# A change to a kernel

A Trainium2 kernel in raw Bass. Each change is traced through the code before it is run; then its result is given, and at the end why.

## The inputs

From the reference program:

~~~python
D_MODEL = 1024
BATCH = 1
SEQ = 512
DEPTH = 2
HEAD_DIM = 64
Q_BLOCK = 128
ROPE_THETA = 10000.0
NORM_EPS = 1e-6
FOX_HEADS = 6
FOX_WIDTH = FOX_HEADS * HEAD_DIM
FORGET_BIAS_LO = 1.0
FORGET_BIAS_HI = 4.0
DIL_HEADS = 6
DIL_WIDTH = DIL_HEADS * HEAD_DIM
DIL_PAIRS = ((128, 1), (512, 4), (2048, 16))
DIL_BLOCK = 128
MLA_HEADS = 4
MLA_Q_RANK = 256
MLA_KV_RANK = 256
MLA_NOPE_DIM = 64
MLA_ROPE_DIM = 32
MLA_V_DIM = 64
MLA_WIDTH = MLA_HEADS * MLA_V_DIM
N_BRANCHES = 3
IN_SIZES = (FOX_WIDTH, FOX_WIDTH, FOX_WIDTH, FOX_HEADS,
            DIL_WIDTH, DIL_WIDTH, DIL_WIDTH,
            MLA_Q_RANK, MLA_KV_RANK, MLA_ROPE_DIM,
            N_BRANCHES * D_MODEL)
IN_WIDTH = sum(IN_SIZES)
D_FF = 2816
N_EXPERTS = 8
TOP_K = 2
D_FF_EXPERT = 1408
N_DENSE = (DEPTH + 1) // 2
N_MOE = DEPTH // 2
PLE_DIM = 256
MAX_POS_OFFSET = 1024
kernel_name = "hybrid_fox_dilated_mla_moe_trunk"
~~~

The reference program's inputs, by name, type and shape:

~~~text
x: float32 [1, 512, 1024]
p: float32 [2, 1, 512, 256]
positions: int32 [1, 512]
mix_norm: float32 [2, 1024]
w_in: float32 [2, 1024, 5926]
b_forget: float32 [2, 6]
mla_q_norm: float32 [2, 256]
mla_kv_norm: float32 [2, 256]
w_uq: float32 [2, 256, 384]
w_ukv: float32 [2, 256, 512]
w_br_fox: float32 [2, 384, 1024]
w_br_dil: float32 [2, 384, 1024]
w_br_mla: float32 [2, 256, 1024]
w_out: float32 [2, 1024, 1024]
ffn_norm: float32 [2, 1024]
w_ffn_gate: float32 [1, 1024, 2816]
w_ffn_up: float32 [1, 1024, 2816]
w_ffn_down: float32 [1, 2816, 1024]
w_router: float32 [1, 1024, 8]
w_exp_gate: float32 [1, 8, 1024, 1408]
w_exp_up: float32 [1, 8, 1024, 1408]
w_exp_down: float32 [1, 8, 1408, 1024]
ple_norm: float32 [2, 1024]
w_ple_gate: float32 [2, 1024, 1024]
w_ple_proj: float32 [2, 256, 1024]
final_norm: float32 [1024]
~~~

## The kernel

This version passes the check below. Parts that the changes do not touch are left out, as marked.

~~~python
from contextlib import ExitStack, contextmanager
import numpy as np
import concourse.bass as bass
from concourse import mybir
F32 = mybir.dt.float32
F32R = mybir.dt.float32r
I32 = mybir.dt.int32
U32 = mybir.dt.uint32
ALU = mybir.AluOpType
ACT = mybir.ActivationFunctionType
P = 128
D = 1024
T = 512
DEPTH = 2
HD = 64
KC = D // P
# ... lines 17 to 22 left out
RANK = 256
# ... lines 24 to 42 left out
C_CKV = C_CQ + RANK
C_KR = C_CKV + RANK
C_GATES = C_KR + ROPE_M
K_IDENT, K_ONES, K_ROTD, K_ROTM = 0, P, 2 * P, 3 * P
K_BIAS = 4 * P
K_FREQ = K_BIAS + 2 * T
K_EPS, K_HALFPI = K_FREQ + 2, K_FREQ + 3
K_IOTA = K_FREQ + 4
K_BEFORE = K_IOTA + EXPERTS
# ... lines 52 to 58 stand in the diff
PI_C = float(np.float32(TWO_PI - PI_A - PI_B))
SIN_MAX = 3.1415925
ROUND_MAGIC = 1.5 * 2.0**23
DIL_PAIRS = ((128, 1), (512, 4), (2048, 16))
def constant_table():
    c = np.zeros((P, K_COLS), np.float32)
    c[:, K_IDENT:K_IDENT + P] = np.eye(P)
    c[:, K_ONES:K_ONES + P] = 1.0
    for base, width, half in ((0, HD, HD // 2), (HD, HD, HD // 2)):
# ... lines 68 to 85 left out
    c[:, K_HALFPI] = np.pi / 2
# ... lines 87 to 90 left out
class Tally:
    def __init__(self, sem, start=CREDIT):
        self.sem, self.base, self.k = sem, start, 0
    def add(self, n=1):
        self.k += n
    def inc(self):
        self.k += 1
        return 1
    def next(self, n=1):
        self.k += n
        return self.base + self.k
    def now(self, back=0):
        return self.base + (self.k - back)
class Tallies:
# ... lines 105 to 110 stand in the diff
        self.negd_landed = Tally(s["negd_landed"], 0)
        self.out_landed = Tally(s["out_landed"], 0)
        self.unit_done = Tally(s["unit_done"])
        self.x_turns = Tally(s["x_turns"])
        self.v_turns = Tally(s["v_turns"])
        self.p_turns = Tally(s["p_turns"])
        self.out_turns = Tally(s["out_turns"])
        self.norm_mm = Tally(s["norm_mm"])
        self.rot_done = Tally(s["rot_done"])
# ... lines 120 to 134 left out
        self.act_step = Tally(s["act_step"])
# ... lines 136 to 150 left out
        self.dve_step = Tally(s["dve_step"])
        self.raw_zeroed = Tally(s["raw_zeroed"])
        self.x_turned = Tally(s["x_turned"])
        self.ang_ready = Tally(s["ang_ready"])
        self.hf_ready = Tally(s["hf_ready"])
        self.hlo_ready = Tally(s["hlo_ready"])
        self.q_ready = Tally(s["q_ready"])
        self.rope_ready = Tally(s["rope_ready"])
# ... lines 159 to 214 left out
def build_trunk(nc, a, out):
    with ExitStack() as ctx:
# ... lines 217 to 228 left out
        const = sb("const", [P, K_COLS])
        gains = sb("gains", [P, 3 * DEPTH + 1, KC])
        gains_r = sb("gains_r", [P, 2 * DEPTH, RANK // P])
        b_forget = sb("b_forget", [FOX_HEADS, DEPTH])
        cos_d, sin_d = sb("cos_d", [P, T]), sb("sin_d", [P, T])
        cos_m, sin_m = sb("cos_m", [P, T]), sb("sin_m", [P, T])
        tmp = sb("tmp", [P, 4, T])
# ... lines 236 to 259 left out
        cq_raw = at("cq_raw", [P, 2, T], F32, at1)
        cn_hi = at("cn_hi", [P, 2, T], F32R, at1 + 4096)
        cn_lo = at("cn_lo", [P, 2, T], F32R, at1 + 8192)
        ckv_raw = at("ckv_raw", [P, 2, T], F32, at1 + 12288)
# ... lines 264 to 285 left out
        trig = at("trig", [P, 4, T], F32, at0 + 2048)
        ident = const[:, K_IDENT:K_IDENT + P]
        ones = const[:, K_ONES:K_ONES + P]
        rot_d = const[:, K_ROTD:K_ROTD + P]
        rot_m = const[0:QK_M, K_ROTM:K_ROTM + QK_M]
        ps = ctx.enter_context(nc.psum_tensor("ps", [P, 8, T], F32))
        def sem(name):
            return ctx.enter_context(nc.semaphore(name))
        w_landed0 = sem("w_landed0")
        w_landed1 = sem("w_landed1")
        e_landed0 = sem("e_landed0")
        e_landed1 = sem("e_landed1")
        e_landed2 = sem("e_landed2")
# ... lines 299 to 304 stand in the diff
        negd_landed = sem("negd_landed")
        out_landed = sem("out_landed")
        unit_done = sem("unit_done")
        x_turns = sem("x_turns")
        v_turns = sem("v_turns")
        p_turns = sem("p_turns")
        out_turns = sem("out_turns")
        norm_mm = sem("norm_mm")
        rot_done = sem("rot_done")
# ... lines 314 to 330 left out
        act_step = sem("act_step")
# ... lines 332 to 346 left out
        dve_step = sem("dve_step")
        raw_zeroed = sem("raw_zeroed")
        x_turned = sem("x_turned")
        ang_ready = sem("ang_ready")
        hf_ready = sem("hf_ready")
        hlo_ready = sem("hlo_ready")
        q_ready = sem("q_ready")
        rope_ready = sem("rope_ready")
# ... lines 355 to 380 left out
        cw_ready = sem("cw_ready")
        y_taken = sem("y_taken")
        y32_ready = sem("y32_ready")
        ylo_ready = sem("ylo_ready")
        moe_step = sem("moe_step")
        expert_act_ready = sem("expert_act_ready")
        tokens_added = sem("tokens_added")
        moe_done = sem("moe_done")
        lo_done = sem("lo_done")
# ... lines 390 to 396 stand in the diff
            rank_done=rank_done, htok_turned=htok_turned, gathered=gathered, sel_turned=sel_turned,
            cw_done=cw_done, y_turned=y_turned, scattered=scattered, hthi_ready=hthi_ready,
            hgeven_ready=hgeven_ready, yhi_ready=yhi_ready, hi_done=hi_done, act_step=act_step,
            sq_ready=sq_ready, root_ready=root_ready, hn_ready=hn_ready, raw_ready=raw_ready,
            k_ready=k_ready, sig_ready=sig_ready, mhi_ready=mhi_ready, ahi_ready=ahi_ready,
            exp_done=exp_done, pt_even=pt_even, ohi_ready=ohi_ready, fz_ready=fz_ready,
            phi_ready=phi_ready, pp_ready=pp_ready, share_ready=share_ready, dve_step=dve_step,
            raw_zeroed=raw_zeroed, x_turned=x_turned, ang_ready=ang_ready, hf_ready=hf_ready,
            hlo_ready=hlo_ready, q_ready=q_ready, rope_ready=rope_ready, v_ready=v_ready,
# ... lines 406 to 417 left out
        def rows(w, chunks):
            return w.rearrange("(c p) n -> p c n", c=chunks)
        block = ctx.enter_context(nc.Block())
        @block.sync
        def _(sp):
            t = Tallies(sems)
            loads = Tally(lo_done)
            landed = [t.w_landed0, t.w_landed1]
            slot = [0]
            def load(src, chunks, width):
                s = slot[0]
                sp.wait_ge(lo_done, loads.now(back=1))
                dst = w_raw[:, s, 0:chunks * width].rearrange("p (c n) -> p c n", c=chunks)
                sp.dma_start(dst, src).then_inc(landed[s].sem, 16)
                loads.add()
                slot[0] = 1 - s
            e_loads = Tally(expert_unit_done, RING)
            e_landed = [t.e_landed0, t.e_landed1, t.e_landed2, t.e_landed3, t.e_landed4, t.e_landed5]
            def load_expert(s, src, chunks, free=1):
                if free:
                    sp.wait_ge(expert_unit_done, e_loads.now(back=RING - free))
                sp.dma_start(ring[s][:, 0:chunks * P].rearrange("p (c n) -> p c n", c=chunks), src).then_inc(e_landed[s].sem, 16)
                e_loads.add()
# ... lines 441 to 447 stand in the diff
                for l in range(DEPTH):
                    for n, name in enumerate(("mix_norm", "ffn_norm", "ple_norm")):
                        sp.dma_start(gains[:, 3 * l + n, :], a[name][l].rearrange("(c p) -> p c", p=P)).then_inc(setup_landed, 16)
                    for n, name in enumerate(("mla_q_norm", "mla_kv_norm")):
                        sp.dma_start(gains_r[:, 2 * l + n, :], a[name][l].rearrange("(c p) -> p c", p=P)).then_inc(setup_landed, 16)
                sp.dma_start(gains[:, 3 * DEPTH, :], a["final_norm"].rearrange("(c p) -> p c", p=P)).then_inc(setup_landed, 16)
                sp.dma_start(b_forget[:], a["b_forget"].rearrange("l h -> h l")).then_inc(setup_landed, 16)
            sp.wait_ge(raw_zeroed, t.raw_zeroed.next())
            for l in range(DEPTH):
                w_in = a["w_in"][l]
                with turns(sp, 3, {loads: 2}) as j:
# ... lines 459 to 463 left out
                with turns(sp, 3, {loads: 2}) as j:
# ... lines 465 to 472 left out
                with turns(sp, KC, {loads: 4}) as m:
# ... lines 474 to 477 left out
                    sp.wait_ge(lo_done, loads.now(back=1))
                    at_chunk = 0
                    for n, src in branches:
                        dst = w_raw[:, s, at_chunk * P:(at_chunk + n) * P].rearrange("p (c n) -> p c n", c=n)
                        sp.dma_start(dst, src).then_inc(landed[s].sem, 16)
# ... lines 483 to 485 left out
                with turns(sp, KC // 2, {loads: 2}) as m:
                    for s in range(2):
                        load(cols(a["w_out"][l], KC, m * 2 * P + s * P), KC, P)
                sp.dma_start(p_tok[:], a["p"][l, 0].rearrange("(b p) d -> p b d", p=P)).then_inc(p_landed, 16)
                def expert(gate_w, up_w, down_w, col0=0):
                    with turns(sp, FB, {loads: 2}) as f:
                        load(cols(gate_w, KC, col0 + f * P), KC, P)
                        load(cols(up_w, KC, col0 + f * P), KC, P)
                    with turns(sp, KC // 2, {loads: 2}) as m:
# ... lines 495 to 505 left out
                if l % 2:
                    sp.wait_ge(tops_ready, t.tops_ready.next())
                    with turns(sp, ROUNDS, {e_loads: EXPERTS * EXPERT_UNITS}) as r:
                        with sp.If(sp.value_load(tops[0:1, bass.ds(r, 1)]) > 0):
                            with turns(sp, EXPERTS, {e_loads: EXPERT_UNITS}) as e:
                                pick = lambda w: w[l // 2, bass.ds(e, 1)].rearrange("o k n -> (o k) n")
                                gate_w, up_w, down_w = pick(a["w_exp_gate"]), pick(a["w_exp_up"]), pick(a["w_exp_down"])
                                with turns(sp, FB // 3, {e_loads: RING}) as f:
# ... lines 514 to 521 left out
                with turns(sp, KC // 2, {loads: 2}) as m:
                    for s in range(2):
                        load(cols(a["w_ple_gate"][l], KC, m * 2 * P + s * P), KC, P)
            for b in range(TB):
                sp.wait_ge(out_ready, t.out_ready.next(2))
                sp.dma_start(out[0, b * P:(b + 1) * P, :], x_tok[:, b, :]).then_inc(out_landed, 16)
            sp.wait_ge(out_landed, 16 * TB)
        @block.gpsimd
        def _(pool):
# ... lines 531 to 543 left out
            def attention(pairs, n_rows):
                pool.wait_ge(q_ready, t.q_ready.now())
                pool.wait_ge(k_ready, t.k_ready.now())
                pool.wait_ge(rope_ready, t.rope_ready.now())
# ... lines 548 to 562 left out
            for l in range(DEPTH):
# ... lines 564 to 575 left out
                t.rope_ready.add(6), t.v_ready.add(3), t.qrow_ready.add()
# ... lines 577 to 581 left out
                t.rope_ready.add(1 + MLA_HEADS), t.v_ready.add(4), t.k_ready.add(4)
# ... lines 583 to 600 left out
        def _(pe):
# ... lines 602 to 604 left out
            pe.nop().then_inc(x_turns, CREDIT)
# ... lines 606 to 624 left out
            def product(dst, s, cols, hi, lo, first=True, last=True):
                n, width = len(cols), dst.shape[0]
                for i, (c, k) in enumerate(cols):
                    wh, wl = w_hi[:, s, c:c + width], w_lo[:, s, c:c + width]
                    nc.tensor.matmul(dst, wh, hi[:, k, :], start=(first and i == 0), stop=False)
                    nc.tensor.matmul(dst, wh, lo[:, k, :], start=False, stop=False)
                    matmul = nc.tensor.matmul(dst, wl, hi[:, k, :], start=False, stop=(last and i == n - 1))
# ... lines 632 to 639 left out
            def first_units(banks, width=P):
                units = [next_unit() for _ in banks]
                for k in range(KC):
                    pe.wait_ge(hlo_ready, t.hlo_ready.next())
                    for bank, unit in zip(banks, units):
                        last = product(ps[:, bank, :], unit, [(k * width, k)], h_hi, h_lo, first=(k == 0), last=(k == KC - 1))
                        if k == KC - 1:
                            last.then_inc(unit_done, t.unit_done.inc())
            def norm_sums(chunks, bank=7):
                for k in range(chunks):
                    pe.wait_ge(sq_ready, t.sq_ready.next())
                    nc.tensor.matmul(ps[:, bank, :], ones, sq[:, k % 2, :], start=(k == 0), stop=(k == chunks - 1)).then_inc(norm_mm, t.norm_mm.inc())
            def turn(dst_bank, src):
                for b in range(TB):
                    last = nc.tensor.transpose(ps[:, dst_bank, b * P:(b + 1) * P], src[:, b * P:(b + 1) * P], ident)
# ... lines 655 to 667 left out
            def attention(pairs, n_rows):
# ... lines 669 to 711 left out
                    t.olo_ready.add()
                pe.wait_ge(rope_ready, t.rope_ready.now())
                pe.wait_ge(q_ready, t.q_ready.now())
                pe.wait_ge(k_ready, t.k_ready.now())
                scores(0, 0)
                with turns(pe, pairs - 1, {t.q_staged: 4, t.v_staged: 4, t.s_taken: 8, t.s_done: 8, t.p_ready: 8, t.pt_even: 4,
                                           t.pt_odd: 4, t.t_done: 8, t.pv_done: 2, t.olo_ready: 1}) as j:
                    pair(j, False)
                pair(pairs - 1, True)
# ... lines 721 to 727 stand in the diff
                for b in range(TB):
                    last = nc.tensor.transpose(ps[:, k % 2, b * P:(b + 1) * P], x_tok[:, b, k * P:(k + 1) * P], ident)
                last.then_inc(x_turns, t.x_turns.inc())
                t.x_turned.add()
            pe.wait_ge(x_turned, t.x_turned.now())
            for l in range(DEPTH):
                norm_sums(KC)
                pe.wait_ge(q_ready, t.q_ready.now())
                pe.wait_ge(k_ready, t.k_ready.now())
# ... lines 737 to 754 left out
                with turns(pe, 3, {t.lo_done: 2, t.unit_done: 2, t.raw_ready: 2, t.rot_done: 2, t.rope_ready: 2}):
# ... lines 756 to 758 left out
                    for s in range(2):
                        pe.wait_ge(raw_ready, t.raw_ready.next())
                        pe.wait_ge(rope_ready, t.rope_ready.now(back=s))
                        nc.tensor.matmul(ps[:, 2 + s, :], rot_d, tmp[:, s, :], start=True, stop=True).then_inc(rot_done, t.rot_done.inc())
                        t.rope_ready.add()
                pe.wait_ge(rope_ready, t.rope_ready.now())
                v_blocks(3)
                pe.wait_ge(v_ready, t.v_ready.now())
                pe.wait_ge(qrow_ready, t.qrow_ready.next())
# ... lines 768 to 777 stand in the diff
                    last = product(ps[0:QK_M, hd, :], s, [(k * MLA_HEADS * QK_M + hd * QK_M, k) for k in range(2)], cn_hi, cn_lo)
                last.then_inc(unit_done, t.unit_done.inc())
                for hd in range(MLA_HEADS):
                    pe.wait_ge(raw_ready, t.raw_ready.next())
# ... lines 782 to 788 stand in the diff
                    last = product(ps[:, hd, :], s, [(k * MLA_HEADS * P + hd * P, k) for k in range(2)], cn_hi, cn_lo)
                last.then_inc(unit_done, t.unit_done.inc())
                pe.wait_ge(rope_ready, t.rope_ready.now())
                for hd in range(MLA_HEADS):
                    pe.wait_ge(raw_ready, t.raw_ready.next())
                    if hd >= 2:
                        pe.wait_ge(v_ready, t.v_ready.now(back=1))
                    turn(4 + hd % 2, tmp[:, hd % 2, :]).then_inc(v_turns, t.v_turns.inc())
                    t.v_ready.add()
# ... lines 798 to 800 left out
                with turns(pe, KC, {t.lo_done: 4, t.unit_done: 4, t.sig_ready: 3, t.mlo_ready: 1}):
# ... lines 802 to 807 left out
                    for b, (c0, c1) in enumerate(((0, 3), (3, 6), (6, 8))):
# ... lines 809 to 821 left out
                norm_sums(KC)
# ... lines 823 to 850 left out
                def turn_h():
                    for bank in range(2 * TB):
                        for k in range(KC // 2):
                            last = nc.tensor.transpose(ps[:, bank, k * P:(k + 1) * P],
                                                       h_hi[:, bank % 2 * (KC // 2) + k, bank // 2 * P:(bank // 2 + 1) * P].bitcast(F32), ident)
                        last.then_inc(htok_turned, t.htok_turned.inc())
                    for bank in range(2 * TB):
                        pe.wait_ge(hthi_ready, t.hthi_ready.next())
                        for k in range(KC // 2):
                            last = nc.tensor.transpose(ps[:, bank, k * P:(k + 1) * P],
                                                       h_lo[:, bank % 2 * (KC // 2) + k, bank // 2 * P:(bank // 2 + 1) * P].bitcast(F32), ident)
                        last.then_inc(htok_turned, t.htok_turned.inc())
                    pe.wait_ge(htlo_ready, t.htlo_ready.next(2 * TB))
                def expert_product(s, chunks, acts):
                    e_landed[s].add(16)
                    pe.wait_ge(e_landed[s].sem, e_landed[s].now())
                    for k in range(chunks):
                        last = nc.tensor.matmul(ps[:, s, 0:CAP], ring[s][:, k * P:(k + 1) * P], acts[:, k, :],
                                                start=(k == 0), stop=(k == chunks - 1))
# ... lines 870 to 880 left out
                def turn_outputs(half):
                    pe.wait_ge(y_taken, t.y_taken.now(back=0 if half else 2))
                    for tile, (j0, _) in enumerate(SLOT_TILES):
# ... lines 884 to 889 left out
                def gathered_expert():
                    pe.wait_ge(sel_ready, t.sel_ready.next())
                    for tile, (j0, _) in enumerate(SLOT_TILES):
# ... lines 893 to 896 left out
                    for pair in range(KC // 2):
                        taken = t.hgodd_ready if pair % 2 else t.hgeven_ready
                        pe.wait_ge(taken.sem, taken.now())
                        for k in (2 * pair, 2 * pair + 1):
                            for i, part in enumerate((h_hi, h_lo)):
# ... lines 902 to 911 left out
                    for tile, (j0, _) in enumerate(SLOT_TILES):
# ... lines 913 to 928 left out
                    for m in range(KC):
# ... lines 930 to 932 left out
                        for tile, (_, r0) in enumerate(SLOT_TILES):
# ... lines 934 to 942 left out
                else:
# ... lines 944 to 953 left out
                    for b in range(TB):
                        for before_b in range(b + 1):
                            lhs = const[:, K_BEFORE:K_BEFORE + P] if before_b == b else ones
# ... lines 957 to 975 left out
                norm_sums(KC)
# ... lines 977 to 995 left out
            norm_sums(KC)
# ... lines 997 to 1005 left out
        def _(act):
            t = Tallies(sems)
            act.nop().then_inc(hi_done, CREDIT)
            act.nop().then_inc(act_step, CREDIT)
# ... lines 1010 to 1027 left out
            act.nop().then_inc(silu_ready, CREDIT)
            act.nop().then_inc(selt_ready, CREDIT)
            landed = [t.w_landed0, t.w_landed1]
            slot = [0]
            A = nc.scalar.activation
            def split_hi(dmas=1):
                s = slot[0]
                landed[s].add(16 * dmas)
                act.wait_ge(landed[s].sem, landed[s].now())
# ... lines 1037 to 1049 stand in the diff
                    A(hi[:, k, :], tmp[:, 2 + k % 2, :], ACT.Copy).then_inc(hn_ready, t.hn_ready.inc())
            def v_blocks(units):
                for j in range(units):
                    split_hi()
                    act.wait_ge(unit_done, t.unit_done.next())
                    act.wait_ge(v_turns, t.v_turns.now(back=min(j, 1)))
                    A(tmp[:, j % 2, :], ps[:, j % 2, :], ACT.Copy).then_inc(raw_ready, t.raw_ready.inc())
                    t.v_turns.add()
            def attention(pairs, pair0):
                def exponentials(s, blocks=range(TB)):
                    if blocks[0] == 0:
                        act.wait_ge(neg_ready, t.neg_ready.next())
                    for qb in blocks:
                        n = (qb + 1) * P
                        A(probs[:, s, qb, 0:n], probs[:, s, qb, 0:n], ACT.Exp, bias=sneg[:, s, qb:qb + 1],
                                 accum_out=ssum[:, s, qb:qb + 1]).then_inc(exp_done, t.exp_done.inc())
                def even_block(kb):
# ... lines 1067 to 1069 left out
                    A(pt[:, o:o + n], ps[:, 4, 0:n], ACT.Copy).then_inc(pt_even, t.pt_even.inc())
# ... lines 1071 to 1073 left out
                def pair(j, last):
# ... lines 1075 to 1079 left out
                    if not last:
                        exponentials(0, (0, 1))
                    even_block(2)
                    if not last:
                        exponentials(0, (2, 3))
                    act.wait_ge(pv_done, t.pv_done.now())
                    A(o_hi[:, pair0 + j, :], ps[:, 6, :], ACT.Copy).then_inc(ohi_ready, t.ohi_ready.inc())
                exponentials(0)
                with turns(act, pairs - 1, {t.neg_ready: 2, t.exp_done: 8, t.t_done: 8, t.pv_done: 2, t.pt_even: 4,
# ... lines 1089 to 1107 stand in the diff
                    split_hi()
                    act.wait_ge(unit_done, t.unit_done.next())
                    A(k_all[0:HD, j * 2, :], ps[0:HD, 1, :], ACT.Copy)
                    A(k_all[0:HD, j * 2 + 1, :], ps[HD:P, 1, :], ACT.Copy).then_inc(k_ready, t.k_ready.inc())
                split_hi()
                t.unit_done.add()
                act.wait_ge(fz_taken, t.fz_taken.next())
                A(scan_t[:, 1, :], scan_t[:, 0, :], ACT.Abs).then_inc(act_step, t.act_step.inc())
                act.wait_ge(act_step, t.act_step.now())
                A(scan_t[:, 2, :], scan_t[:, 1, :], ACT.Exp, scale=-1.0).then_inc(act_step, t.act_step.inc())
                act.wait_ge(act_step, t.act_step.now())
                A(scan_t[:, 3, :], scan_t[:, 2, :], ACT.Ln, bias=1.0).then_inc(fz_ready, t.fz_ready.inc())
                v_blocks(3)
                attention(3, 0)
                with turns(act, 3, {t.hi_done: 2, t.w_landed0: 16, t.w_landed1: 16, t.unit_done: 2, t.raw_ready: 2, t.rope_ready: 2}):
                    for s in range(2):
                        split_hi()
                        act.wait_ge(unit_done, t.unit_done.next())
                        act.wait_ge(rope_ready, t.rope_ready.now(back=s))
                        A(tmp[:, s, :], ps[:, s, :], ACT.Copy, scale=HD**-0.5 if s == 0 else 1.0).then_inc(raw_ready, t.raw_ready.inc())
                    t.rope_ready.add(2)
                act.wait_ge(rope_ready, t.rope_ready.now())
                v_blocks(3)
                attention(3, 3)
                for n in range(5):
                    split_hi()
                    act.wait_ge(unit_done, t.unit_done.next())
                    if n == 4:
                        act.wait_ge(v_turns, t.v_turns.now())
                        A(tmp[0:QK_M, 0, :], ps[0:QK_M, 4, :], ACT.Copy).then_inc(raw_ready, t.raw_ready.inc())
# ... lines 1138 to 1146 stand in the diff
                for hd in range(MLA_HEADS):
# ... lines 1148 to 1154 stand in the diff
                act.wait_ge(rope_ready, t.rope_ready.now())
                for hd in range(MLA_HEADS):
                    A(k_all[0:NOPE, hd, :], ps[0:NOPE, hd, :], ACT.Copy).then_inc(k_ready, t.k_ready.inc())
                    act.wait_ge(v_turns, t.v_turns.now(back=min(hd, 1)))
                    A(tmp[:, hd % 2, :], ps[:, hd, :], ACT.Copy).then_inc(raw_ready, t.raw_ready.inc())
                    t.v_turns.add()
                attention(2, 6)
                with turns(act, KC, {t.hi_done: 4, t.w_landed0: 32, t.w_landed1: 64, t.unit_done: 4, t.sig_ready: 3,
                                     t.m_ready: 1, t.mhi_ready: 1, t.mlo_ready: 1}) as m:
                    for b in range(3):
# ... lines 1165 to 1167 left out
                        A(sg[:, b, :], ps[:, b, :], ACT.Sigmoid).then_inc(sig_ready, t.sig_ready.inc())
# ... lines 1169 to 1171 left out
                    A(m_hi[:, m, :], tmp[:, 0, :], ACT.Copy).then_inc(mhi_ready, t.mhi_ready.inc())
                    t.mlo_ready.add()
                with turns(act, KC // 2, {t.hi_done: 2, t.w_landed0: 16, t.w_landed1: 16, t.unit_done: 2}):
# ... lines 1175 to 1178 left out
                norm(x, KC, 7, D)
                for c in range(PLE // P):
                    act.wait_ge(p_turns, t.p_turns.next())
                    A(p_hi[:, c, :], ps[:, 4 + c, :], ACT.Copy).then_inc(phi_ready, t.phi_ready.inc())
                norm_hi(range(KC), h_hi)
                def expert():
                    with turns(act, FB, {t.hi_done: 2, t.w_landed0: 16, t.w_landed1: 16, t.unit_done: 2, t.af_ready: 1,
# ... lines 1186 to 1189 left out
                        A(sg[:, 0, :], ps[:, 0, :], ACT.Silu).then_inc(sig_ready, t.sig_ready.inc())
# ... lines 1191 to 1193 left out
                        A(a_hi[:, f, :], tmp[:, 0, :], ACT.Copy).then_inc(ahi_ready, t.ahi_ready.inc())
                    with turns(act, KC // 2, {t.hi_done: 2, t.w_landed0: 16, t.w_landed1: 16, t.unit_done: 2}):
# ... lines 1196 to 1198 left out
                def gate_block(n):
                    act.wait_ge(expert_unit_done, t.expert_unit_done.next())
                    A(silu[:, n, :], ps[:, 2 * n, 0:CAP], ACT.Silu).then_inc(silu_ready, t.silu_ready.inc())
                    t.expert_unit_done.add()
                def upper_outputs(half):
                    for tile in range(2):
                        act.wait_ge(y32_ready, t.y32_ready.next())
                        A(y_hi[:, tile, half * T:(half + 1) * T], tmp[:, 2 * half + tile, :], ACT.Copy)\
                            .then_inc(yhi_ready, t.yhi_ready.inc())
                def gathered_expert():
                    for tile in range(2):
                        act.wait_ge(sel_turned, t.sel_turned.next())
                        A(sel_t[:, tile, :], ps[:, 4 + tile, :], ACT.Copy).then_inc(selt_ready, t.selt_ready.inc())
                    for pair in range(0, KC // 2, 2):
                        act.wait_ge(gathered, t.gathered.next())
                        A(hg[:, 2 * pair:2 * pair + 2, :], ps[:, 6, 0:2 * CAP].rearrange("p (k n) -> p k n", k=2), ACT.Copy)\
# ... lines 1215 to 1224 left out
                if l % 2 == 0:
                    with turns(act, 2, {t.hi_done: EXPERT_UNITS, t.w_landed0: 8 * EXPERT_UNITS, t.w_landed1: 8 * EXPERT_UNITS,
# ... lines 1227 to 1229 left out
                else:
# ... lines 1231 to 1233 left out
                    for bank in range(2 * TB):
                        A(h_hi[:, bank, :], ps[:, bank, :], ACT.Copy).then_inc(hthi_ready, t.hthi_ready.inc())
                    act.wait_ge(gap_ready, t.gap_ready.next())
                    A(route[:, 9, :, 0:1], route[:, 8, :, 0:1], ACT.Exp).then_inc(share_ready, t.share_ready.inc())
# ... lines 1238 to 1246 left out
                norm(x, KC, 7, D)
                def embedded(n):
                    A(pp[:, n, :], ps[:, n % 7, :], ACT.Copy).then_inc(pp_ready, t.pp_ready.inc())
                split_hi()
                act.wait_ge(unit_done, t.unit_done.next())
                for k in range(2):
                    norm_hi((k,), h_hi)
                    embedded(k)
                norm_hi((2,), h_hi)
                split_hi()
                act.wait_ge(unit_done, t.unit_done.next())
                for k in range(3, KC):
                    embedded(k - 1)
                    norm_hi((k,), h_hi)
                embedded(KC - 1)
                def gates(split):
                    for s in range(2):
# ... lines 1264 to 1267 left out
                        A(sg[:, s, :], ps[:, 2 + s, :], ACT.Sigmoid).then_inc(sig_ready, t.sig_ready.inc())
                        t.x_upd.add()
                gate_turns = KC // 2 - last_layer
                with turns(act, gate_turns, {t.hi_done: 2, t.w_landed0: 16, t.w_landed1: 16, t.unit_done: 2, t.x_upd: 2, t.sig_ready: 2}):
# ... lines 1272 to 1275 left out
            norm(x, KC, 7, D)
        @block.vector
        def _(dve):
# ... lines 1279 to 1281 left out
            dve.nop().then_inc(x_turned, CREDIT)
            dve.nop().then_inc(ang_ready, CREDIT)
            dve.nop().then_inc(hf_ready, CREDIT)
            dve.nop().then_inc(hlo_ready, CREDIT)
            dve.nop().then_inc(q_ready, CREDIT)
            dve.nop().then_inc(rope_ready, CREDIT)
# ... lines 1288 to 1309 left out
            dve.nop().then_inc(htlo_ready, CREDIT)
            dve.nop().then_inc(sel_ready, CREDIT)
            dve.nop().then_inc(hgodd_ready, CREDIT)
            dve.nop().then_inc(expert_act_ready, CREDIT)
            dve.nop().then_inc(tokens_added, CREDIT)
            dve.nop().then_inc(moe_done, CREDIT)
            dve.nop().then_inc(cw_ready, CREDIT)
            dve.nop().then_inc(y_taken, CREDIT)
            dve.nop().then_inc(y32_ready, CREDIT)
# ... lines 1319 to 1328 stand in the diff
                for k in range(chunks):
                    dve.wait_ge(hlo_ready, t.hlo_ready.now())
                    V.scalar_tensor_tensor(out=tmp[:, 2 + k % 2, :], in0=src[:, k, :], scalar=gain[:, k:k + 1],
                                                  in1=rstd[:], op0=ALU.mult, op1=ALU.mult).then_inc(hf_ready, t.hf_ready.inc())
                    if k:
                        dve.wait_ge(hf_ready, t.hf_ready.now(back=1))
                        lower(k - 1)
                dve.wait_ge(hf_ready, t.hf_ready.now())
                lower(chunks - 1)
            def rope(s, bank, n_rows, cos_t, sin_t, outs):
                dve.wait_ge(raw_ready, t.raw_ready.next())
                dve.wait_ge(rope_ready, t.rope_ready.now())
                V.tensor_tensor(tmp[0:n_rows, 2, :], tmp[0:n_rows, s, :], cos_t[0:n_rows, :], ALU.mult)
                dve.wait_ge(rot_done, t.rot_done.next())
                V.tensor_tensor(tmp[0:n_rows, 3, :], ps[0:n_rows, bank, :], sin_t[0:n_rows, :], ALU.mult).then_inc(dve_step, t.dve_step.inc())
                dve.wait_ge(dve_step, t.dve_step.now())
                for dst, r0, r1 in outs:
                    last = V.tensor_tensor(dst, tmp[r0:r1, 2, :], tmp[r0:r1, 3, :], ALU.add)
                last.then_inc(rope_ready, t.rope_ready.inc())
# ... lines 1348 to 1353 left out
            def attention(pairs, pair0, kind):
                def maxima(s):
                    for qb in range(TB):
# ... lines 1357 to 1359 left out
                        V.tensor_tensor_reduce(out=probs[:, s, qb, 0:n], in0=ps[:, qb, 0:n],
                                                      in1=const[:, K_BIAS + kind * T + T - n:K_BIAS + (kind + 1) * T],
                                                      scale=1.0, scalar=-3e38, op0=ALU.add, op1=ALU.max,
# ... lines 1363 to 1395 left out
            def routing():
# ... lines 1397 to 1401 left out
                iota = const[:, K_IOTA:K_IOTA + EXPERTS]
                for n, src, index, hot in ((1, 0, 3, 4), (2, 5, 6, 7)):
                    for b in range(TB):
                        last = V.max(out=r(n, b), in_=r(src, b))
                    last.then_inc(dve_step, t.dve_step.inc())
                    dve.wait_ge(dve_step, t.dve_step.now())
                    for b in range(TB):
                        last = V.max_index(out=route_i[:, b, :], in_max=r(n, b), in_values=r(src, b))
# ... lines 1410 to 1439 left out
                for bank in range(2 * TB):
                    V.tensor_copy(h_lo[:, bank, :], ps[:, bank, :]).then_inc(htlo_ready, t.htlo_ready.inc())
                dve.wait_ge(rank_done, t.rank_done.next())
                dve.wait_ge(mask_ready, t.mask_ready.now())
                V.scalar_tensor_tensor(out=route[:, 6], in0=ps[:, 5, 0:TB * EXPERTS].rearrange("p (b e) -> p b e", b=TB), scalar=1.0,
                                       in1=route[:, 3], op0=ALU.add, op1=ALU.mult).then_inc(dve_step, t.dve_step.inc())
                dve.wait_ge(dve_step, t.dve_step.now())
                V.tensor_scalar(rank_tab[:, :, 0:EXPERTS], route[:, 6], 1.0, None, ALU.subtract)
                V.reduce_max(gate[0:1, 3:4], ps[0:1, 5, TB * EXPERTS:(TB + 1) * EXPERTS], mybir.AxisListType.X)\
                    .then_inc(dve_step, t.dve_step.inc())
                dve.wait_ge(dve_step, t.dve_step.now())
                for r in range(ROUNDS):
                    last = V.tensor_scalar(tops[:, r:r + 1], gate[0:1, 3:4], float(r * CAP), None, ALU.subtract)
# ... lines 1453 to 1458 stand in the diff
            for n in range(2):
                ang, turns_n = trig[:, n, :], tmp[:, 0, :]
                V.tensor_scalar(ang, trig[:, 3, :], const[:, K_FREQ + n:K_FREQ + n + 1], None, ALU.mult).then_inc(dve_step, t.dve_step.inc())
                dve.wait_ge(dve_step, t.dve_step.now())
                V.tensor_scalar(turns_n, ang, 1.0 / TWO_PI, ROUND_MAGIC, ALU.mult, ALU.add).then_inc(dve_step, t.dve_step.inc())
                dve.wait_ge(dve_step, t.dve_step.now())
                V.tensor_scalar(turns_n, turns_n, ROUND_MAGIC, None, ALU.subtract).then_inc(dve_step, t.dve_step.inc())
                dve.wait_ge(dve_step, t.dve_step.now())
                for part in (PI_A, PI_B, PI_C):
# ... lines 1468 to 1479 stand in the diff
                with turns(dve, 3, {t.unit_done: 2, t.q_ready: 1}) as j:
                    dve.wait_ge(unit_done, t.unit_done.next())
                    V.tensor_scalar(q_all[0:HD, j * 2, :], ps[0:HD, 0, :], HD**-0.5, None, ALU.mult)
                    V.tensor_scalar(q_all[0:HD, j * 2 + 1, :], ps[HD:P, 0, :], HD**-0.5, None, ALU.mult).then_inc(q_ready, t.q_ready.inc())
                    t.unit_done.add()
                dve.wait_ge(unit_done, t.unit_done.next())
                V.tensor_scalar(scan_t[:, 0, :], ps[0:FOX_HEADS, 5, :], b_forget[:, l:l + 1], None, ALU.add).then_inc(fz_taken, t.fz_taken.inc())
                dve.wait_ge(fz_taken, t.fz_taken.now())
                V.tensor_scalar(scan[:, 1, :], scan_t[:, 0, :], 0.0, None, ALU.min).then_inc(dve_step, t.dve_step.inc())
# ... lines 1489 to 1493 left out
                while d < T:
                    src, dst = scan[:, at_row, :], scan[:, 1 - at_row, :]
                    V.tensor_copy(dst[:, 0:d], src[:, 0:d]).then_inc(dve_step, t.dve_step.inc())
                    dve.wait_ge(dve_step, t.dve_step.now())
                    add = V.tensor_tensor(dst[:, d:T], src[:, d:T], src[:, 0:T - d], ALU.add)
                    d, at_row = 2 * d, 1 - at_row
                    if d < T:
                        add.then_inc(dve_step, t.dve_step.inc())
                        dve.wait_ge(dve_step, t.dve_step.now())
                    else:
                        add.then_inc(negd_ready, t.negd_ready.inc())
# ... lines 1505 to 1510 stand in the diff
                        t.unit_done.add()
                        rope(s, 2 + s, P, cos_d, sin_d, [(dst[0:HD, j * 2, :], 0, HD), (dst[0:HD, j * 2 + 1, :], HD, P)])
# ... lines 1513 to 1524 stand in the diff
                    dve.wait_ge(v_turns, t.v_turns.next())
                    V.tensor_copy(v_all[:, :, hd * HD:(hd + 1) * HD],
                                         ps[:, 4 + hd % 2, :].rearrange("p (b n) -> p b n", b=TB)[:, :, NOPE:P]).then_inc(v_ready, t.v_ready.inc())
                attention(2, 6, 0)
                with turns(dve, KC, {t.unit_done: 4, t.sig_ready: 3, t.dve_step: 2, t.m_ready: 1, t.mhi_ready: 1, t.mlo_ready: 1}) as m:
                    dve.wait_ge(unit_done, t.unit_done.next(4))
                    dve.wait_ge(sig_ready, t.sig_ready.next(3))
                    for b in range(3):
                        last = V.tensor_tensor(tmp[:, b, :], sg[:, b, :], ps[:, 3 + b, :], ALU.mult)
# ... lines 1534 to 1546 left out
                norm(x, KC, gains[:, 3 * l + 1, :], h_hi, h_lo)
# ... lines 1548 to 1563 left out
                def select(e):
# ... lines 1565 to 1567 left out
                    for b in range(TB):
                        last = V.tensor_scalar(sel[:, b, :], const[:, K_SLOTS:K_SLOTS + CAP], rank_e[:, b, :], None, ALU.is_equal)
# ... lines 1570 to 1643 left out
                norm(x, KC, gains[:, 3 * l + 2, :], h_hi, h_lo)
# ... lines 1645 to 1656 left out
            for k in range(KC):
                V.scalar_tensor_tensor(out=x[:, k, :], in0=x[:, k, :], scalar=gains[:, 3 * DEPTH, k:k + 1],
# ... lines 1659 to 1666 left out
def kernel(**inputs):
# ... lines 1668 to 1673 left out
    tables = {"const": constant_table()}
    for name in _INS + ["const"]:
# ... lines 1676 to 1682 left out
~~~

## The check

Each version is built for the chip and then run in the instruction-level simulator with its race detector on. The run must end, and the outputs must be finite and agree with the reference within bounds. A version can fail by a data race, a semaphore race, a deadlock, NaN or inf, wrong values, a read of memory that it has not written, or a refusal by the build. The simulator fills memory that was never written with NaN and refuses most reads of bytes that still belong to an earlier tile.

## Change 1, to the kernel above

~~~diff
--- before.py
+++ after.py
@@ -52,7 +52,7 @@
 K_SLOTS = K_BEFORE + P
 K_COLS = K_SLOTS + CAP
 EXPERT_UNITS = 2 * FB + KC
-SETUP_LANDED = 16 * (2 + 5 * DEPTH + 2)
+SETUP_LANDED = 16 * (1 + 5 * DEPTH + 2)
 TWO_PI = 2 * np.pi
 PI_A = 6.28125
 PI_B = float(np.float32(np.round((TWO_PI - PI_A) * 2**21) / 2**21))
@@ -105,6 +105,7 @@
     def __init__(self, s):
         self.w_landed0 = Tally(s["w_landed0"], 0)
         self.w_landed1 = Tally(s["w_landed1"], 0)
+        self.table_landed = Tally(s["table_landed"], 0)
         self.setup_landed = Tally(s["setup_landed"], 0)
         self.x_landed = Tally(s["x_landed"], 0)
         self.p_landed = Tally(s["p_landed"], 0)
@@ -299,6 +300,7 @@
         e_landed3 = sem("e_landed3")
         e_landed4 = sem("e_landed4")
         e_landed5 = sem("e_landed5")
+        table_landed = sem("table_landed")
         setup_landed = sem("setup_landed")
         x_landed = sem("x_landed")
         p_landed = sem("p_landed")
@@ -390,7 +392,7 @@
         q_staged = sem("q_staged")
         v_staged = sem("v_staged")
         sems = dict(
-            w_landed0=w_landed0, w_landed1=w_landed1, setup_landed=setup_landed, x_landed=x_landed,
+            w_landed0=w_landed0, w_landed1=w_landed1, setup_landed=setup_landed, table_landed=table_landed, x_landed=x_landed,
             p_landed=p_landed, negd_landed=negd_landed, out_landed=out_landed, unit_done=unit_done,
             x_turns=x_turns, v_turns=v_turns, p_turns=p_turns, out_turns=out_turns, norm_mm=norm_mm,
             rot_done=rot_done, s_done=s_done, t_done=t_done, pv_done=pv_done, route_done=route_done,
@@ -441,7 +443,7 @@
             def cols(w, chunks, c0, width=P):
                 start = c0 if isinstance(c0, int) else sp.snap(c0)
                 return rows(w, chunks)[:, :, bass.ds(start, width)]
-            sp.dma_start(const[:], a["const"]).then_inc(setup_landed, 16)
+            sp.dma_start(const[:], a["const"]).then_inc(table_landed, 16)
             sp.dma_start(x_tok[:], a["x"][0].rearrange("(b p) d -> p b d", p=P)).then_inc(x_landed, 16)
             sp.dma_start(pos_i[:], a["positions"].to_broadcast([P, T])).then_inc(setup_landed, 16)
             with nc.allow_non_contiguous_dma(reason="small gain vectors"):
@@ -721,7 +723,7 @@
                 pe.wait_ge(s_taken, t.s_taken.now())
                 pe.wait_ge(olo_ready, t.olo_ready.now())
             pe.wait_ge(x_landed, 16)
-            pe.wait_ge(setup_landed, SETUP_LANDED)
+            pe.wait_ge(table_landed, 16)
             for k in range(KC):
                 if k >= 2:
                     pe.wait_ge(x_turned, t.x_turned.now(back=1))
@@ -768,10 +770,12 @@
                 attention(3, HD + 1)
                 for n in range(5):
                     product(ps[:, n, :], next_unit(), block_cols(KC), h_hi, h_lo).then_inc(unit_done, t.unit_done.inc())
+                    if n == 2:
+                        norm_sums(2)
                 pe.wait_ge(raw_ready, t.raw_ready.next())
                 nc.tensor.matmul(ps[0:QK_M, 5, :], rot_m, tmp[0:QK_M, 0, :], start=True, stop=True).then_inc(rot_done, t.rot_done.inc())
                 t.rope_ready.add()
-                norm_sums(2)
+                norm_sums(2, 6)
                 pe.wait_ge(hlo_ready, t.hlo_ready.next(2))
                 s = next_unit()
                 for hd in range(MLA_HEADS):
@@ -782,7 +786,6 @@
                     pe.wait_ge(rope_ready, t.rope_ready.now(back=min(hd, 1)))
                     nc.tensor.matmul(ps[0:QK_M, 5 + hd % 2, :], rot_m, tmp[0:QK_M, hd % 2, :], start=True, stop=True).then_inc(rot_done, t.rot_done.inc())
                     t.rope_ready.add()
-                norm_sums(2)
                 pe.wait_ge(hlo_ready, t.hlo_ready.next(2))
                 s = next_unit()
                 for hd in range(MLA_HEADS):
@@ -1037,13 +1040,17 @@
                 act.wait_ge(unit_done, t.hi_done.now(back=1))
                 A(w_hi[:, s, :], w_raw[:, s, :], ACT.Copy).then_inc(hi_done, t.hi_done.inc())
                 slot[0] = 1 - s
-            def norm(src, chunks, bank, dim):
+            def squares(src, chunks):
                 for k in range(chunks):
                     act.wait_ge(norm_mm, t.norm_mm.now(back=1))
                     A(sq[:, k % 2, :], src[:, k, :], ACT.Square).then_inc(sq_ready, t.sq_ready.inc())
                     t.norm_mm.add()
+            def root(bank, dim):
                 act.wait_ge(norm_mm, t.norm_mm.now())
                 A(rstd[:], ps[:, bank, :], ACT.Sqrt, bias=const[:, K_EPS:K_EPS + 1], scale=1.0 / dim).then_inc(root_ready, t.root_ready.inc())
+            def norm(src, chunks, bank, dim):
+                squares(src, chunks)
+                root(bank, dim)
             def norm_hi(blocks, hi):
                 for k in blocks:
                     act.wait_ge(hf_ready, t.hf_ready.next())
@@ -1089,19 +1096,21 @@
                                             t.ohi_ready: 1}) as j:
                     pair(j, False)
                 pair(pairs - 1, True)
-            for n, (cos_t, sin_t) in enumerate(((cos_d, sin_d), (cos_m, sin_m))):
-                act.wait_ge(ang_ready, t.ang_ready.next())
-                A(sin_t[:], trig[:, n, :], ACT.Sin)
-                A(trig[:, 2 + n, :], trig[:, n, :], ACT.Abs).then_inc(act_step, t.act_step.inc())
-                act.wait_ge(act_step, t.act_step.now())
-                A(cos_t[:], trig[:, 2 + n, :], ACT.Sin, scale=-1.0, bias=const[:, K_HALFPI:K_HALFPI + 1]).then_inc(act_step, t.act_step.inc())
-            act.wait_ge(x_turned, t.x_turned.next(KC))
+            act.wait_ge(table_landed, 16)
             for _ in range(2):
                 split_hi()
+            act.wait_ge(x_turned, t.x_turned.next(KC))
             for l in range(DEPTH):
                 last_layer = l == DEPTH - 1
                 norm(x, KC, 7, D)
                 norm_hi(range(KC), h_hi)
+                if l == 0:
+                    for n, (cos_t, sin_t) in enumerate(((cos_d, sin_d), (cos_m, sin_m))):
+                        act.wait_ge(ang_ready, t.ang_ready.next())
+                        A(sin_t[:], trig[:, n, :], ACT.Sin)
+                        A(trig[:, 2 + n, :], trig[:, n, :], ACT.Abs).then_inc(act_step, t.act_step.inc())
+                        act.wait_ge(act_step, t.act_step.now())
+                        A(cos_t[:], trig[:, 2 + n, :], ACT.Sin, scale=-1.0, bias=const[:, K_HALFPI:K_HALFPI + 1]).then_inc(act_step, t.act_step.inc())
                 with turns(act, 3, {t.hi_done: 2, t.w_landed0: 16, t.w_landed1: 16, t.unit_done: 2, t.k_ready: 1}) as j:
                     split_hi()
                     t.unit_done.add()
@@ -1138,9 +1147,13 @@
                     else:
                         dst = cq_raw if n < 2 else ckv_raw
                         A(dst[:, n % 2, :], ps[:, n, :], ACT.Copy).then_inc(act_step, t.act_step.inc())
-                act.wait_ge(act_step, t.act_step.now())
-                norm(cq_raw, 2, 7, RANK)
-                norm_hi(range(2), cn_hi)
+                    if n in (1, 3):
+                        act.wait_ge(act_step, t.act_step.now())
+                        squares(dst, 2)
+                    if n == 2:
+                        root(7, RANK)
+                        norm_hi(range(2), cn_hi)
+                root(6, RANK)
                 split_hi()
                 act.wait_ge(unit_done, t.unit_done.next())
                 t.rope_ready.add()
@@ -1148,7 +1161,6 @@
                     act.wait_ge(rope_ready, t.rope_ready.now(back=min(hd, 1)))
                     A(tmp[0:QK_M, hd % 2, :], ps[0:QK_M, hd, :], ACT.Copy, scale=QK_M**-0.5).then_inc(raw_ready, t.raw_ready.inc())
                     t.rope_ready.add()
-                norm(ckv_raw, 2, 7, RANK)
                 norm_hi(range(2), cn_hi)
                 split_hi()
                 act.wait_ge(unit_done, t.unit_done.next())
@@ -1319,10 +1331,13 @@
             dve.nop().then_inc(ylo_ready, CREDIT)
             dve.nop().then_inc(moe_step, CREDIT)
             V = nc.vector
-            def norm(src, chunks, gain, hi, lo):
+            def inverse_root():
                 dve.wait_ge(root_ready, t.root_ready.next())
                 V.reciprocal(rstd[:], rstd[:]).then_inc(dve_step, t.dve_step.inc())
                 dve.wait_ge(dve_step, t.dve_step.now())
+            def norm(src, chunks, gain, hi, lo, inverted=False):
+                if not inverted:
+                    inverse_root()
                 def lower(k):
                     dve.wait_ge(hn_ready, t.hn_ready.next())
                     V.tensor_tensor(lo[:, k, :], tmp[:, 2 + k % 2, :], hi[:, k, :].bitcast(F32), ALU.subtract).then_inc(hlo_ready, t.hlo_ready.inc())
@@ -1453,6 +1468,10 @@
                 last.then_inc(tops_ready, t.tops_ready.inc())
                 dve.wait_ge(tops_ready, t.tops_ready.now())
             V.memset(w_raw[:], 0.0).then_inc(raw_zeroed, t.raw_zeroed.inc())
+            for k in range(KC):
+                dve.wait_ge(x_turns, t.x_turns.next())
+                V.tensor_copy(x[:, k, :], ps[:, k % 2, :]).then_inc(x_turned, t.x_turned.inc())
+            dve.wait_ge(table_landed, 16)
             dve.wait_ge(setup_landed, SETUP_LANDED)
             V.tensor_copy(trig[:, 3, :], pos_i[:]).then_inc(dve_step, t.dve_step.inc())
             dve.wait_ge(dve_step, t.dve_step.now())
@@ -1468,12 +1487,7 @@
                     V.scalar_tensor_tensor(out=ang, in0=turns_n, scalar=-part, in1=ang, op0=ALU.mult, op1=ALU.add).then_inc(dve_step, t.dve_step.inc())
                     dve.wait_ge(dve_step, t.dve_step.now())
                 V.tensor_scalar(ang, ang, SIN_MAX, -SIN_MAX, ALU.min, ALU.max).then_inc(ang_ready, t.ang_ready.inc())
-            for k in range(KC):
-                dve.wait_ge(x_turns, t.x_turns.next())
-                V.tensor_copy(x[:, k, :], ps[:, k % 2, :]).then_inc(x_turned, t.x_turned.inc())
             dve.wait_ge(x_turned, t.x_turned.now())
-            dve.wait_ge(act_step, t.act_step.now() + 4)
-            t.act_step.add(4)
             for l in range(DEPTH):
                 norm(x, KC, gains[:, 3 * l, :], h_hi, h_lo)
                 V.memset(q_all[HD:HD + 1, :, :], 1.0).then_inc(qrow_ready, t.qrow_ready.inc())
@@ -1505,6 +1519,9 @@
                 assert at_row == 1
                 v_blocks(3)
                 attention(3, 0, 0)
+                if l == 0:
+                    dve.wait_ge(act_step, t.act_step.now() + 4)
+                    t.act_step.add(4)
                 V.memset(k_all[HD:HD + 1, :, :], 0.0).then_inc(qrow_ready, t.qrow_ready.inc())
                 with turns(dve, 3, {t.unit_done: 2, t.raw_ready: 2, t.rot_done: 2, t.dve_step: 2, t.rope_ready: 2}) as j:
                     for s, dst in enumerate((q_all, k_all)):
@@ -1513,12 +1530,15 @@
                 v_blocks(3)
                 attention(3, 3, 1)
                 t.unit_done.add(5)
+                norm(cq_raw, 2, gains_r[:, 2 * l, :], cn_hi, cn_lo)
+                dve.wait_ge(hlo_ready, t.hlo_ready.now())
                 rope(0, 5, QK_M, cos_m, sin_m, [(k_all[NOPE:QK_M, hd, :], NOPE, QK_M) for hd in range(MLA_HEADS)])
-                norm(cq_raw, 2, gains_r[:, 2 * l, :], cn_hi, cn_lo)
+                inverse_root()
                 t.unit_done.add()
                 for hd in range(MLA_HEADS):
                     rope(hd % 2, 5 + hd % 2, QK_M, cos_m, sin_m, [(q_all[0:QK_M, hd, :], 0, QK_M)])
-                norm(ckv_raw, 2, gains_r[:, 2 * l + 1, :], cn_hi, cn_lo)
+                dve.wait_ge(rope_ready, t.rope_ready.now())
+                norm(ckv_raw, 2, gains_r[:, 2 * l + 1, :], cn_hi, cn_lo, inverted=True)
                 t.unit_done.add()
                 for hd in range(MLA_HEADS):
                     t.raw_ready.add()
~~~

### Trace

1. Hunks in order:
 - SETUP_LANDED drops one DMA.
 - `table_landed` is added as tally, semaphore and dict entry; the const load increments it.
 - PE's setup wait becomes a table wait.
 - In the MLA part, PE sums cq squares after unit 2 (bank 7) and ckv squares into bank 6; the later sum is removed.
 - ACT's `norm` splits into `squares` and `root`.
 - ACT's trig block moves into layer 0, after `norm_hi`; the two first splits move before the `x_turned` wait.
 - ACT interleaves squares and roots with units 0..4.
 - DVE gets `inverse_root` and an `inverted` flag.
 - The DVE x copies move before the trig work, and its `act_step` wait moves after the first attention.
 - The DVE MLA order changes, with two added waits.

2. Setup counts. The loads left on `setup_landed` are pos_i (1), five per layer (10), final gain and b_forget (2): 13. The constant is 16 * (1 + 10 + 2) = 208 = 13 * 16. The table has one DMA of 16, and each wait asks for 16. Only full totals are awaited, as the Trainium skill's DMA page demands. The name is in the dict, and `Tallies` reads that key.

3. Who reads const, and after what? PE reads `ident` and `ones` after its table wait. ACT reads `K_EPS` and `K_HALFPI` after `act.wait_ge(table_landed, 16)`. DVE reads `K_FREQ` after its own table wait. Gains and b_forget are read only by DVE in the printed code, after `SETUP_LANDED`. Pool's setup lines are left out, and no printed Pool line reads const.

4. Start-up progress. DVE clears w_raw, then for k = 0..7 waits `x_turns` and copies bank k%2. PE at k = 2 waits for `x_turned` back one, which frees bank 0. The copies no longer sit behind the trig work. ACT's early splits need only SP's loads, which need `raw_zeroed`, incremented first by DVE. No cycle appears.

5. ACT's layer 0 norm can now run while DVE computes the angles. ACT writes sq and rstd; DVE writes trig and `tmp[:, 0, :]`. rstd is touched by DVE only after the angles. ACT's `norm_hi` reads tmp slots 2 and 3 after `hf_ready`, later still in DVE's program. The definitions of sq and rstd are left out.

6. Trig on ACT: for n = 0 and 1 it waits `ang_ready`, writes sin, then `trig[:, 2+n]`, then cos. For n = 1 it overwrites slot 3, whose last DVE read (the n = 1 multiply) precedes the second `ang_ready` behind a `dve_step` wait. The four `act_step` increments remain ACT's first four; the forget gate's two follow in the same FIFO. DVE waits for base + 4, a value only those four reach first. The first printed reader of cos and sin is `rope` in the dilated turns, after that wait. On layer 1 no further add is made.

7. Does anything overwrite trig while ACT still reads it? DVE no longer waits before the layer loop, so its row memset and the first q copies into `q_all` can overlap ACT's Sin work. trig starts at `at0 + 2048`; the placement of `q_all` and of whatever else shares `at0` is left out. Most other candidates are ordered: the gate and the scan come after ACT's later splits or `k_ready`, and scores wait for `k_ready`, which follows the trig block in ACT's FIFO. Only `q_all` writes are free of it, and no printed line places them on trig. This stays open without evidence of a fault.

8. MLA sums, PE against ACT. ACT's splits run two units ahead because of the first two. At n = 1 ACT waits unit 1, copies `cq_raw[1]`, waits `act_step`, and makes two squares. Their `norm_mm` waits concern earlier sums: k = 0 asks for all but the previous one, k = 1 for all previous. PE finishes unit 2, then takes both `sq_ready` values and sums into bank 7. ACT at n = 2 copies bank 2, then `root(7)` gets both `norm_mm` values. PE can meanwhile run units 3 and 4, whose splits were issued at n = 1 and n = 2. No wait closes a loop here.

9. `norm_hi` at n = 2 needs `hf_ready` from DVE. DVE, after its attention, runs `norm(cq_raw...)`, which needs `root_ready`, already given, and `hn_ready`, given by this `norm_hi`. DVE no longer runs rope first; had it done so, it would need `raw_ready` from n = 4, behind this `norm_hi`. The order fits.

10. ckv: at n = 3 ACT squares `ckv_raw`; at n = 4 it copies the rope rows and raises `raw_ready`. PE rotates into bank 5, then sums into bank 6. `root(6)` waits for those two sums. Both sides now make 2 + 2 sums, and DVE takes two roots.

11. rstd reuse: can `root(6)` overwrite rstd under the cq norm? ACT has waited both `hf_ready` values in `norm_hi`, and each is raised by the DVE instruction that reads rstd. It cannot. DVE then inverts after the second `root_ready`, waits `dve_step`, and uses the value later with `inverted=True`. No other printed write to rstd lies between.

12. Bank 6: earlier it held `pv` results; PE waits `olo_ready` at the end of attention, and ACT's o_hi copy precedes its MLA work. Afterwards PE rotates hd = 1 into bank 6. It first waits that head's `raw_ready`, raised by ACT after `root(6)`, so the read is over. hd = 3 waits the rope that read hd = 1 or later. The cq sum in bank 7 is read by `root(7)` only; the bank's next writer is PE's later `w_out` product, behind many ACT results.

13. tmp slots 2 and 3: the cq norm ends with `lower(1)`; `dve.wait_ge(hlo_ready, ...)` then covers its reads before rope rewrites slot 2. Before the ckv norm, the added `rope_ready` wait covers the last rope's reads. Between q ropes, the wait inside `rope` remains. The Trainium skill's VectorE page says the DRAIN after every DVE op does not make same-engine dependences safe, so these waits matter, and they are present.

14. `cn_hi` and `cn_lo` reuse: ACT's second `norm_hi` follows its `unit_done` wait for the q product, so PE has read the first contents; DVE's `lower` waits `hn_ready`. PE's two `hlo_ready.next(2)` keep their order, cq then ckv. `rope_ready` counts also keep theirs: the k rope, then four heads.

15. Weighing: the counts agree, no cycle was found, and the new rstd, bank 6 and tmp orders each have a closing wait. The riskiest new access is ACT's late read of trig beside early layer 0 writes. Its cos and sin results are closed by `dve.wait_ge(act_step, t.act_step.now() + 4)`; an overlay with `q_all` would make a data race, but no printed line shows one. The forecast is a pass, with a data race as the main alternative.

Verdict before the run: it passes the check (chance of passing: 69 in 100).

### Result

The version passed the check.

## Why change 1 passed

A near version failed with a data race:

~~~text
RaceCondition: Single-core race (core 0)
WRITE(tmp) without proper synchronization with prior op READ(tmp) which is DVE instruction #370, but this WRITE is only synchronized with DVE instructions through #369.
Prior Instruction I-8198 : DVE TensorTensor wait:S[dve_step]>=62 out=[dt.float32@q_all_53_set+1536:[[3072, 96], [1, 512]]] in=[dt.float32@tmp_set+1024:[[2048, 96], [1, 512]], dt.float32@tmp_set+1536:[[2048, 96], [1, 512]]] op=AluOpType.add  update:S[rope_ready]++1
[cut]
~~~

From that version to this one:

~~~diff
--- before.py
+++ after.py
@@ -1538,4 +1538,5 @@
                 for hd in range(MLA_HEADS):
                     rope(hd % 2, 5 + hd % 2, QK_M, cos_m, sin_m, [(q_all[0:QK_M, hd, :], 0, QK_M)])
+                dve.wait_ge(rope_ready, t.rope_ready.now())
                 norm(ckv_raw, 2, gains_r[:, 2 * l + 1, :], cn_hi, cn_lo, inverted=True)
                 t.unit_done.add()
~~~

The change moves the reciprocal for the ckv norm to before the q ropes and calls `norm(..., inverted=True)` after them. In the kernel before the change that norm ran a reciprocal and `dve.wait_ge(dve_step, t.dve_step.now())` between the last rope and its first `tmp` write, which protected those reads. With `inverted=True` only a `hlo_ready` wait, already met, remains before `scalar_tensor_tensor` writes `tmp[:, 2 + k % 2, :]`.

The near version lacks only `dve.wait_ge(rope_ready, t.rope_ready.now())`. Its message names the prior read: the add into `q_all` at +1536, which is head 3, reading `tmp` at +1024 and +1536, slots 2 and 3, and incrementing `rope_ready`. The write is synchronized only through #369, the read is #370. The message as printed does not show the writer; it is likely the first ckv norm multiply. The added wait covers exactly that increment.

The deciding rule is the checker's, shown by the message: a write on DVE needs a wait or an explicit drain covering the prior DVE read of the same bytes. The VectorE page states only that the DRAIN after every DVE op does not make a same-engine read-after-write safe. Whether the missing wait would give wrong data on a chip was not run.

The trace in hindsight. The forecast was right. Step 13 decided it: "Before the ckv norm, the added `rope_ready` wait covers the last rope's reads." That is the access the near version raced on. Step 7 has one false claim: "Only `q_all` writes are free of it". The last `lower` in DVE's layer 0 norm writes `h_lo[:, 7, :]` after ACT's last `norm_hi`, so it too can run beside the trig block. Step 13 also overstates the VectorE page: it says "same-engine dependences", but the page speaks of read-after-write, and the pair here is a write after a read. The pass settles the doubt about layer 0 writes over trig for the simulated run. Steps 5 and 7 rested on left-out definitions.

To carry over. When a norm's reciprocal is hoisted above other work on the same engine, check whether the wait that went with it also guarded scratch slots that the work between now reads last.
